# Start phase: whole-input loading into idle buffers, split DMA issue queues, and the first three norms' squares and sums pulled ahead of the first feed-forward

A Trainium2 kernel in raw Bass, reviewed for correctness before it was run.

## The reference

~~~python
import math
import jax, jax.numpy as jnp
from jax import lax
import numpy as np
D_MODEL = 1024
BATCH = 1
SEQ = 1024
DEPTH = 1
DEC_BATCH = 8
DEC_SEQ = 8
PAST_LEN = 8192
PAGE_SIZE = 128
D_MIX = D_MODEL
POOL_WIDTH = D_MIX // 2
POOL_WINDOWS = (2, 4, 8, 16)
N_POOL_GROUPS = len(POOL_WINDOWS)
POOL_GROUP = POOL_WIDTH // N_POOL_GROUPS
POOL_BUF = max(POOL_WINDOWS) - 1
GLA_WIDTH = D_MIX - POOL_WIDTH
GLA_HEADS = 4
GLA_HEAD_V = GLA_WIDTH // GLA_HEADS
GLA_HEAD_K = GLA_HEAD_V // 2
GLA_KEY = GLA_HEADS * GLA_HEAD_K
GLA_GATE_RANK = 16
GLA_GATE_NORM = 16.0
GLA_CHUNK = 64
IN_SIZES = (POOL_WIDTH, GLA_KEY, GLA_KEY, GLA_WIDTH, GLA_GATE_RANK, GLA_WIDTH)
D_IN = sum(IN_SIZES)
D_FF = 2816
N_ADA = 9
EPS = 1e-6
kernel_name = "hymba_pool_gla_macaron_adaln_step"
def rms_norm(x, g):
    x32 = x.astype(jnp.float32)
    y = x32 * lax.rsqrt(jnp.mean(x32 * x32, axis=-1, keepdims=True) + EPS)
    return (y * g.astype(jnp.float32)).astype(x.dtype)
def modulate(h, shift, scale):
    return h * (1 + scale) + shift
def swiglu(h, w_up, w_down):
    g, u = jnp.split(h @ w_up, 2, axis=-1)
    return (jax.nn.silu(g) * u) @ w_down
def split_in(proj):
    outs, off = [], 0
    for s in IN_SIZES:
        outs.append(proj[..., off:off + s])
        off += s
    return outs
def pool_mixer(u, buf, pos0, w_pool, pool_scale):
    B, T, P = u.shape
    ext = jnp.concatenate([buf.astype(u.dtype), u], axis=1).astype(jnp.float32)
    cs = jnp.concatenate([jnp.zeros((B, 1, P), jnp.float32), jnp.cumsum(ext, axis=1)], axis=1)
    pos = pos0 + jnp.arange(T, dtype=jnp.int32)
    cur = ext[:, POOL_BUF:, :]
    outs = []
    for g, w in enumerate(POOL_WINDOWS):
        lo, hi = g * POOL_GROUP, (g + 1) * POOL_GROUP
        win = cs[:, POOL_BUF + 1:POOL_BUF + 1 + T, lo:hi] - cs[:, POOL_BUF + 1 - w:POOL_BUF + 1 - w + T, lo:hi]
        cnt = jnp.minimum(pos + 1, w).astype(jnp.float32)[None, :, None]
        p = win / cnt - cur[:, :, lo:hi]
        outs.append(p @ w_pool[g].astype(jnp.float32))
    z = jnp.concatenate(outs, axis=-1) * pool_scale.astype(jnp.float32)
    new_buf = ext[:, -POOL_BUF:, :]
    return z.astype(u.dtype), new_buf
def gla_mixer(q, k, v, log_a, S0):
    B, T, H, dk = q.shape
    C = math.gcd(T, GLA_CHUNK)
    N = T // C
    def blk(t):
        return t.reshape(B, N, C, H, t.shape[-1]).transpose(0, 3, 1, 2, 4)
    q, k, v, log_a = blk(q), blk(k), blk(v), blk(log_a)
    b = jnp.cumsum(log_a, axis=3)
    b_last = b[:, :, :, -1:, :]
    q_in = q * jnp.exp(b) * (dk ** -0.5)
    k_in = k * jnp.exp(-b)
    k_dec = k * jnp.exp(b_last - b)
    mask = jnp.tril(jnp.ones((C, C), dtype=bool))
    att = jnp.where(mask, jnp.einsum('bhncd,bhnsd->bhncs', q_in, k_in), 0.0)
    o = jnp.einsum('bhncs,bhnse->bhnce', att, v)
    upd = jnp.einsum('bhnsd,bhnse->bhnde', k_dec, v)
    decay = jnp.exp(b_last[:, :, :, 0, :])
    def step(S, xs):
        dec, u = xs
        return dec[..., None] * S + u, S
    S_fin, S_prev = lax.scan(step, S0, (jnp.moveaxis(decay, 2, 0), jnp.moveaxis(upd, 2, 0)))
    S_prev = jnp.moveaxis(S_prev, 0, 2)
    o = o + jnp.einsum('bhncd,bhnde->bhnce', q_in, S_prev)
    o = o.transpose(0, 2, 3, 1, 4).reshape(B, T, H, v.shape[-1])
    return o, S_fin
def layer(x, c, pool_buf, gla_S, pos0, ln1, ln_mix, ln2, w_ada, b_ada, w_f1_up, w_f1_down,
          w_in, w_gk2, b_gk2, w_pool, pool_scale, gla_norm, w_out, w_f2_up, w_f2_down):
    B, T, _ = x.shape
    ada = jax.nn.silu(c) @ w_ada + b_ada
    sh1, sc1, g1, shm, scm, gm, sh2, sc2, g2 = [a[:, None, :] for a in jnp.split(ada, N_ADA, axis=-1)]
    h = modulate(rms_norm(x, ln1), sh1, sc1)
    x = x + 0.5 * g1 * swiglu(h, w_f1_up, w_f1_down)
    h = modulate(rms_norm(x, ln_mix), shm, scm)
    u, q, k, v, glr, og = split_in(h @ w_in)
    z_pool, new_buf = pool_mixer(u, pool_buf, pos0, w_pool, pool_scale)
    log_a = jax.nn.log_sigmoid((glr @ w_gk2 + b_gk2).astype(jnp.float32)) / GLA_GATE_NORM
    f32 = jnp.float32
    o, S_new = gla_mixer(q.reshape(B, T, GLA_HEADS, GLA_HEAD_K).astype(f32),
                         k.reshape(B, T, GLA_HEADS, GLA_HEAD_K).astype(f32),
                         v.reshape(B, T, GLA_HEADS, GLA_HEAD_V).astype(f32),
                         log_a.reshape(B, T, GLA_HEADS, GLA_HEAD_K),
                         gla_S.astype(f32))
    o = rms_norm(o, gla_norm).reshape(B, T, GLA_WIDTH) * jax.nn.silu(og.astype(f32))
    mix = jnp.concatenate([z_pool, o.astype(x.dtype)], axis=-1) @ w_out
    x = x + gm * mix
    h = modulate(rms_norm(x, ln2), sh2, sc2)
    x = x + 0.5 * g2 * swiglu(h, w_f2_up, w_f2_down)
    return x, new_buf.astype(x.dtype), S_new.astype(x.dtype)
def setup_inputs(seed: int = 0) -> dict:
    key = jax.random.key(seed)
    ks = jax.random.split(key, 24)
    def nrm(k, shape, scale=1.0):
        return jax.random.normal(k, shape, jnp.float32) * scale
    return {
        "x_prompt": nrm(ks[0], (BATCH, SEQ, D_MODEL)),
        "x_sample": nrm(ks[1], (DEC_BATCH, DEC_SEQ, D_MODEL)),
        "state_pool": nrm(ks[2], (DEPTH, DEC_BATCH, POOL_BUF, POOL_WIDTH)),
        "state_gla": nrm(ks[3], (DEPTH, DEC_BATCH, GLA_HEADS, GLA_HEAD_K, GLA_HEAD_V), 0.5),
        "c_prompt": nrm(ks[4], (BATCH, D_MODEL)),
        "c_sample": nrm(ks[5], (DEC_BATCH, D_MODEL)),
        "ln_ffn1": 1.0 + nrm(ks[6], (DEPTH, D_MODEL), 0.05),
        "ln_mix": 1.0 + nrm(ks[7], (DEPTH, D_MODEL), 0.05),
        "ln_ffn2": 1.0 + nrm(ks[8], (DEPTH, D_MODEL), 0.05),
        "w_ada": nrm(ks[9], (DEPTH, D_MODEL, N_ADA * D_MODEL), 0.5 * D_MODEL ** -0.5),
        "b_ada": nrm(ks[10], (DEPTH, N_ADA * D_MODEL), 0.01),
        "w_ffn1_up": nrm(ks[11], (DEPTH, D_MODEL, 2 * D_FF), D_MODEL ** -0.5),
        "w_ffn1_down": nrm(ks[12], (DEPTH, D_FF, D_MODEL), D_FF ** -0.5),
        "w_in": nrm(ks[13], (DEPTH, D_MODEL, D_IN), D_MODEL ** -0.5),
        "w_gk2": nrm(ks[14], (DEPTH, GLA_GATE_RANK, GLA_KEY), GLA_GATE_RANK ** -0.5),
        "b_gk2": nrm(ks[15], (DEPTH, GLA_KEY), 0.1),
        "w_pool": nrm(ks[16], (DEPTH, N_POOL_GROUPS, POOL_GROUP, POOL_GROUP), POOL_GROUP ** -0.5),
        "pool_scale": 1.0 + nrm(ks[17], (DEPTH, POOL_WIDTH), 0.1),
        "gla_norm": 1.0 + nrm(ks[18], (DEPTH, GLA_HEAD_V), 0.05),
        "w_out": nrm(ks[19], (DEPTH, D_MIX, D_MODEL), D_MIX ** -0.5),
        "w_ffn2_up": nrm(ks[20], (DEPTH, D_MODEL, 2 * D_FF), D_MODEL ** -0.5),
        "w_ffn2_down": nrm(ks[21], (DEPTH, D_FF, D_MODEL), D_FF ** -0.5),
        "ln_final": 1.0 + nrm(ks[22], (D_MODEL,), 0.05),
    }
def reference(x_prompt, x_sample, state_pool, state_gla, c_prompt, c_sample,
              ln_ffn1, ln_mix, ln_ffn2, w_ada, b_ada, w_ffn1_up, w_ffn1_down,
              w_in, w_gk2, b_gk2, w_pool, pool_scale, gla_norm, w_out,
              w_ffn2_up, w_ffn2_down, ln_final):
    bp = x_prompt.shape[0]
    xp, xs = x_prompt, x_sample
    pool_p, gla_p, pool_s, gla_s = [], [], [], []
    for l in range(DEPTH):
        w = (ln_ffn1[l], ln_mix[l], ln_ffn2[l], w_ada[l], b_ada[l], w_ffn1_up[l], w_ffn1_down[l],
             w_in[l], w_gk2[l], b_gk2[l], w_pool[l], pool_scale[l], gla_norm[l], w_out[l],
             w_ffn2_up[l], w_ffn2_down[l])
        buf0 = jnp.zeros((bp, POOL_BUF, POOL_WIDTH), xp.dtype)
        S0 = jnp.zeros((bp, GLA_HEADS, GLA_HEAD_K, GLA_HEAD_V), jnp.float32)
        xp, nb_p, ns_p = layer(xp, c_prompt, buf0, S0, 0, *w)
        xs, nb_s, ns_s = layer(xs, c_sample, state_pool[l], state_gla[l], PAST_LEN, *w)
        pool_p.append(nb_p); gla_p.append(ns_p); pool_s.append(nb_s); gla_s.append(ns_s)
    y_prompt = rms_norm(xp, ln_final)
    y_sample = rms_norm(xs, ln_final)
    new_pool_prompt = jnp.stack(pool_p)
    new_gla_prompt = jnp.stack(gla_p)
    new_pool_sample = jnp.stack(pool_s)
    new_gla_sample = jnp.stack(gla_s)
    return (y_prompt, y_sample, new_pool_prompt, new_gla_prompt, new_pool_sample, new_gla_sample)
_drawn_inputs = setup_inputs
def setup_inputs(seed=0):
    import zlib
    import numpy as np
    out = dict(_drawn_inputs(seed))
    spreads = {}
    factors = {'ln_ffn1': 5.772, 'ln_ffn2': 8.0, 'pool_scale': 9.245, 'gla_norm': 25.813}
    for name, (base, spread) in spreads.items():
        noise = np.random.default_rng([zlib.crc32(name.encode()), seed]).standard_normal(out[name].shape)
        drawn = base * np.exp(spread * noise) if base else spread * noise
        out[name] = __import__('jax').numpy.asarray(drawn.astype(out[name].dtype))
    for name, factor in factors.items():
        out[name] = (out[name] * factor).astype(out[name].dtype)
    return out
~~~

## The kernel before

This version passed the check below.

Parts that the change does not touch are left out, as marked.

~~~python
from contextlib import ExitStack
import numpy as np
import concourse.bass as bass
from concourse import mybir
F32 = mybir.dt.float32
F32R = mybir.dt.float32r
U32 = mybir.dt.uint32
ALU = mybir.AluOpType
ACT = mybir.ActivationFunctionType
P = 128
D = 1024
KT = D // P
SEQ = 1024
NSEQ, TSEQ = 8, 8
NS = NSEQ * TSEQ
TOK = SEQ + NS
F = 2816
NF = F // P
FB = 2
NB = NF // FB
CH0 = (0, 384, 768)
CHN = (384, 384, 320)
NC = 3
CMAX = 384
LASTP = CHN[2] - NS
HEADS, DK, DV = 4, 64, 128
GC = 64
PW = (2, 4, 8, 16)
HALO = 15
EW = HALO + LASTP + NSEQ * (HALO + TSEQ)
SB = HALO + LASTP
SW = HALO + TSEQ
EPS = 1e-6
NADA = 9
AU = 512
NAU = NADA * D // AU
AU_FIRST = NAU - NB
V_U, V_Q, V_K, V_V, V_GLR, V_OG = 0, 512, 768, 1024, 1536, 1552
PROJ = ([("glr", 0, V_GLR)] + [("k", j, V_K + P * j) for j in range(2)] + [("q", j, V_Q + P * j) for j in range(2)]
        + [("v", j, V_V + P * j) for j in range(4)] + [("u", j, V_U + P * j) for j in range(4)]
        + [("og", j, V_OG + P * j) for j in range(4)])
NPROJ = len(PROJ)
NORM5 = (2, 0, 1)
UPC = NPROJ + KT
IDX = {(kind, j): i for i, (kind, j, _) in enumerate(PROJ)}
RING = 6
W_F1, W_MIX, W_F2 = 0, NB * 6, NB * 6 + NC * UPC
NWS = 3
NXIN = 3
PAIRS = (3, 3, 2)
R_BADA, R_LN1, R_LNM, R_LN2, R_BGK, R_PS, R_GN, R_END = 0, 72, 80, 88, 96, 98, 102, 103
C_ID, C_RM, C_RATIO, C_CM, C_SM, C_SEQ, C_SEL, C_END = 0, 128, 576, 636, 700, 764, 772, 782
def constants():
    c = np.zeros((P, C_END), np.float32)
    c[:, C_ID:C_ID + P] = np.eye(P)
    c[:, C_RM:C_RM + CMAX] = (np.arange(CMAX) % GC != 0)
    c[:, C_RM + CMAX:C_RM + CMAX + NS] = (np.arange(NS) % TSEQ != 0)
    for g, w in enumerate(PW):
        c[:, C_RATIO + HALO * g:C_RATIO + HALO * (g + 1)] = w / np.minimum(np.arange(HALO) + 1, w)
    s, t = np.arange(P)[:, None] % GC, np.arange(GC)[None]
    c[:, C_CM:C_CM + GC] = s <= t
# ... lines 62 to 78 left out
def program(nc, i, o):
    es = ExitStack()
    def sem(name):
        return es.enter_context(nc.semaphore(name))
    def sb(name, shape, dt=F32, ctx=es):
        return ctx.enter_context(nc.sbuf_tensor(name, shape, dt))
    with es:
# ... lines 86 to 96 left out
        coef = sb("coef", [P, 3, KT, 9])
        def tb(k):
            return tmp[:, k * CMAX:(k + 1) * CMAX]
        with ExitStack() as ffn:
# ... lines 101 to 103 left out
            al = sb("al", [P, FB, TOK], F32R, ffn)
            with ExitStack() as first:
                aws = sb("aws", [P, 2, AU], F32, first)
                csT = sb("csT", [P, KT, 32], F32, first)
                aev = sb("aev", [P, AU], F32, first)
            with ExitStack() as last:
                lnf = sb("lnf", [P, D], F32, last)
                rsf = sb("rsf", [P, 9, 8], F32, last)
        with ExitStack() as start:
            xin = sb("xin", [P, NXIN, D], F32, start)
            vin = sb("vin", [R_END, P], F32, start)
            cin = sb("cin", [9, D], F32, start)
            ai2 = sb("ai2", [P, AU_FIRST - 4, KT, AU], F32, start)
        with ExitStack() as end:
            yst = sb("yst", [P, 2, D], F32, end)
        with ExitStack() as mix:
# ... lines 120 to 125 left out
            E = sb("E", [P, 4, EW], F32, mix)
            attS = sb("attS", [P, 4, P], F32, mix)
            S = sb("S", [P, 3, 2, DV], F32, mix)
# ... lines 129 to 133 left out
            TA = sb("TA", [P, EW], F32, mix)
            TB = sb("TB", [P, EW], F32, mix)
            wp = sb("wp", [P, 4, P], F32, mix)
            wg = sb("wg", [16, 2 * P], F32, mix)
            halo = sb("halo", [P, 4, HALO], F32, mix)
            vtmp = sb("vtmp", [P, CMAX], F32, mix)
            bl = sb("bl", [P, 2, 12], F32, mix)
            dec = sb("dec", [P, 2, 12], F32, mix)
        glr = vtmp
        kx = t1[0:NS, :, :].rearrange("p j n -> p (j n)")
        ps = [es.enter_context(nc.psum_tensor(f"bank{b}", [P, 512], F32)) for b in range(8)]
        s_x = [sem(f"x_loaded{k}") for k in range(NXIN)]; s_ai = [sem(f"first_ada_weights{k}") for k in range(AU_FIRST)]
        s_small = sem("small_loaded"); s_ones = sem("ones_set")
        s_tr = sem("pe_start_transposes"); s_trev = sem("start_transposes_copied")
        s_cs = sem("silu_c_ready")
        s_aw = [sem(f"ada_weights_loaded{k}") for k in range(2)]
        s_apc = sem("ada_piece_used"); s_apf = sem("first_ada_sums"); s_asel = sem("ada_selected"); s_aevc = sem("ada_sums_copied")
        s_ada = sem("ada_unit_stored"); s_coef = sem("norm_coefficients")
        s_ws = [sem(f"weight_loaded{k}") for k in range(NWS)]
        s_whi = sem("weight_high"); s_wsp = sem("weight_split")
        s_up = [sem("up_done1"), sem("up_done2")]; s_down = [sem("down_done1"), sem("down_done2")]
# ... lines 155 to 173 left out
        s_ft = sem("final_turned"); s_fsq = sem("final_squares"); s_fl = sem("final_mean"); s_fy = sem("final_rsqrt"); s_fo = sem("final_scaled")
        s_out = [sem("y_stored0"), sem("y_stored1")]; s_lnf = sem("ln_final_loaded"); s_cp = sem("pool_rows_passed")
        block = es.enter_context(nc.Block())
        ident = cst[:, C_ID:C_ID + P]
        def sample_rows(g):
            return E[:, g, SB:SB + NSEQ * SW].rearrange("p (s w) -> p s w", w=SW)
        def sample_u(g):
            return sample_rows(g)[:, :, HALO:SW]
        def seqs(ap):
            return ap.rearrange("p (s t) -> p s t", t=TSEQ)
        def norm_bank(q):
            return ps[7] if q >= 3 else ps[4]
        def cols(w, c0):
            return w[:, c0:c0 + P].rearrange("(k p) n -> p k n", p=P)
        def unit_of(u, first):
            return (u % FB, u // FB) if first else divmod(u, NC)
        def ada_unit(u):
            return i["w_ada"][:, AU * u:AU * (u + 1)].rearrange("(k p) n -> p k n", p=P)
        @block.sync
        def _(sp):
            sp.dma_start(cst[:, :], i["const"]).then_inc(s_small, 16)
            sp.dma_start(cin[0:1, :], i["c_prompt"]).then_inc(s_small, 16)
            sp.dma_start(cin[1:9, :], i["c_sample"]).then_inc(s_small, 16)
            for name, r, n in (("b_ada", R_BADA, 72), ("ln_ffn1", R_LN1, 8), ("ln_mix", R_LNM, 8), ("ln_ffn2", R_LN2, 8),
                               ("b_gk2", R_BGK, 2), ("pool_scale", R_PS, 4), ("gla_norm", R_GN, 1)):
                sp.dma_start(vin[r:r + n, :], i[name].rearrange("a (r p) -> (a r) p", p=P)).then_inc(s_small, 16)
            for t in range(NXIN):
                sp.dma_start(xin[:, t, :], i["x_prompt"][0, P * t:P * (t + 1), :]).then_inc(s_x[t], 16)
            for u in range(4):
                sp.dma_start(ai[:, u, :, :], ada_unit(u)).then_inc(s_ai[u], 16)
            for u in range(4, AU_FIRST):
                sp.dma_start(ai2[:, u - 4, :, :], ada_unit(u)).then_inc(s_ai[u], 16)
            sp.dma_start(o["pool_s"][0, :, 0:HALO - TSEQ, :], i["state_pool"][0, :, TSEQ:HALO, :]).then_inc(s_cp, 16)
            def load_w(n, slot, src, trip=0):
                if not isinstance(n, int) or n >= NWS:
                    sp.wait_ge(s_wsp, n - NWS + 1)
                sp.dma_start(ws[:, slot, :].rearrange("p (k n) -> p k n", n=P) if len(src.shape) == 3 else ws[:, slot, :],
                             src).then_inc(s_ws[slot], 16)
            def load_ada(n, slot, src):
                if not isinstance(n, int) or n >= 2:
                    sp.wait_ge(s_apc, n - 1)
                sp.dma_start(aws[:, slot, :], src).then_inc(s_aw[slot], 16)
            def ffn_tiles(up, down, base, b, adas=None):
                srcs = []
                for f in range(FB):
                    for half in range(2):
                        c0 = b * (FB * P) + (F * half + P * f)
                        srcs.append(up[:, bass.ds(c0, P)].rearrange("(k p) n -> p k n", p=P))
                for f in range(FB):
                    srcs.append(down[bass.ds(b * (FB * P) + P * f, P), :])
                for t, src in enumerate(srcs):
                    load_w(b * 6 + (base + t), (base + t) % NWS, src)
                if adas is not None:
                    for k in range(KT):
                        load_ada(b * KT + k, k % 2,
                                 i["w_ada"][P * k:P * (k + 1), bass.ds(b * AU + AU_FIRST * AU, AU)])
            ffn_tiles(i["w_ffn1_up"], i["w_ffn1_down"], W_F1, 0, True)
            with sp.Fori(1, NB) as b:
                ffn_tiles(i["w_ffn1_up"], i["w_ffn1_down"], W_F1, b, True)
            for c in range(NC):
                for u in range(UPC):
                    n = W_MIX + UPC * c + u
                    src = cols(i["w_in"], PROJ[u][2]) if u < NPROJ else cols(i["w_out"], P * (u - NPROJ))
                    load_w(n, n % NWS, src)
                    if c == 0 and u == 0:
                        sp.wait_ge(s_down[0], 24 * NB)
                        sp.wait_ge(s_act[0], 6 * NB)
                        sp.dma_start(wg[:, :], i["w_gk2"]).then_inc(m_ld, 16)
                        sp.dma_start(wp[:, :, :], i["w_pool"].rearrange("g p n -> p g n")).then_inc(m_ld, 16)
                        sp.dma_start(rows[0:NSEQ * HALO, :], i["state_pool"].rearrange("a b r d -> (a b r) d")).then_inc(m_ld, 16)
                        for j in range(2):
                            sp.dma_start(S0[:, j, :, :], i["state_gla"][0, :, 2 * j:2 * j + 2, :, :]
                                         .rearrange("s h d e -> (h d) s e")).then_inc(m_ld, 16)
                    if c == 2 and u == UPC - 1:
                        sp.wait_ge(m_uc, 1)
                        sp.dma_start(o["pool_p"][0, 0, :, :], rows[0:HALO, :]).then_inc(m_ust, 16)
                        sp.wait_ge(m_uc, 2)
                        sp.dma_start(o["pool_s"][0, :, HALO - TSEQ:HALO, :], rows[NS:2 * NS, :]).then_inc(m_ust, 16)
                        sp.wait_ge(g_s, 16)
                        for j in range(2):
# ... lines 254 to 265 left out
            for t in range(9):
# ... lines 267 to 269 left out
                else:
                    sp.dma_start(o["y_s"].rearrange("b t d -> (b t) d"), yst[0:NS, t % 2, :]).then_inc(s_out[t % 2], 16)
            sp.wait_ge(s_out[0], 16 * 5)
            sp.wait_ge(s_out[1], 16 * 4)
            sp.wait_ge(m_ust, 32)
            sp.wait_ge(m_st, 64)
            sp.wait_ge(s_cp, 16)
        @block.tensor
        def _(pe):
            def split_product(out, w_hi, w_lo, x_hi, x_lo, depth):
# ... lines 280 to 282 left out
                return mm
            def ada_rows(bank, k, w):
                q = k % 4
                return pe.matmul(bank[32 * q:32 * q + 32, :], csT[:, k, :], w, start=(k < 4), stop=(k >= 4))
            def ada_piece(n, k, slot):
                pe.wait_ge(s_aw[slot], n * 64 + 16 * (k // 2 + 1))
                ada_rows(ps[7], k, aws[:, slot, :]).then_inc(s_apc, 1)
            def ada_select(bank):
                for a in range(4):
                    mm = pe.matmul(bank[:, 10 * a:10 * a + 10], aev[:, P * a:P * (a + 1)], cst[:, C_SEL:C_SEL + 10],
                                   start=True, stop=True)
                mm.then_inc(s_asel, 1)
            def ones_sum(q, n):
                pe.wait_ge(n_add, KT * (q + 1))
                if q:
                    pe.wait_ge(n_v, q)
                pe.matmul(norm_bank(q)[:, 0:n], ones[:, :], tb(2)[:, 0:n], start=True, stop=True).then_inc(n_ss, 1)
            def ffn(which, base, b, q0, adas, first, last):
                whi = lambda s: (lambda k: wh[:, s, P * k:P * (k + 1)])
                wlo = lambda s: (lambda k: wl[:, s, P * k:P * (k + 1)])
                for u in range(3 * FB):
                    f, c = unit_of(u, first)
                    sl = slice(CH0[c], CH0[c] + CHN[c])
                    if first and f == 0:
                        pe.wait_ge(n_lo, KT * (q0 + c + 1))
                    if c == 0:
                        pe.wait_ge(s_wsp, b * 6 + (base + 2 * f + 2))
                    if not (first and u < 2):
                        pe.wait_ge(s_a[which], b * 6 + (u - 1))
                    for half in range(2):
                        bank = ps[2 * (u % 2) + half][:, 0:CHN[c]]
                        s = 2 * f + half
                        mm = split_product(bank, whi(s), wlo(s), lambda k: hh[:, k, sl], lambda k: hl[:, k, sl], KT)
                    mm.then_inc(s_up[which], 1)
                    if first and (which, u) in ((0, 0), (0, 2), (1, 0)):
                        c = 2 if which else u // 2 + 1
                        ones_sum(q0 + c, CHN[c])
                    if adas:
                        if u < 4:
                            if u == 0:
                                pe.wait_ge(s_ada, b + AU_FIRST)
                            ada_piece(b, 2 * u, 0)
                            ada_piece(b, 2 * u + 1, 1)
                pe.wait_ge(s_wsp, b * 6 + (base + 6))
                for c in range(NC):
                    sl = slice(CH0[c], CH0[c] + CHN[c])
                    pe.wait_ge(s_act[which], b * 6 + (4 + c))
                    for m in range(KT):
# ... lines 331 to 338 left out
                    if adas and c == 0:
                        pe.wait_ge(s_aevc, b + (AU_FIRST + 1))
                        ada_select(ps[7])
                    if which == 0 and last and c == 1:
# ... lines 343 to 347 left out
            def final_turn(t):
# ... lines 349 to 354 left out
                for k in range(KT):
                    mm = pe.transpose(ps[2 * (t % 2) + k // 4][0:w, P * (k % 4):P * (k % 4 + 1)], xT[:, k, P * t:P * t + w], ident)
                mm.then_inc(s_ft, 1)
            pe.wait_ge(s_small, 16 * 10)
            pe.transpose(ps[0][:, 0:R_END], vin[:, :], cst[0:R_END, C_ID:C_ID + R_END]).then_inc(s_tr, 1)
            for k in range(KT):
                mm = pe.transpose(ps[1][:, 9 * k:9 * k + 9], cin[:, P * k:P * (k + 1)], cst[0:9, C_ID:C_ID + 9])
            mm.then_inc(s_tr, 1)
            for t in range(9):
                pe.wait_ge(s_x[t % NXIN], 16 * (t // NXIN + 1))
                n = P if t < 8 else NS
                for a in range(2):
                    bank = 2 + (2 * t + a) % 4
                    if 2 * t + a >= 4:
                        pe.wait_ge(s_trev, 2 * t + a - 3)
                    for k in range(4):
                        mm = pe.transpose(ps[bank][:, n * k:n * k + n], xin[0:n, t % NXIN, P * (4 * a + k):P * (4 * a + k + 1)],
                                          cst[0:n, C_ID:C_ID + n])
                    mm.then_inc(s_tr, 1)
            pe.wait_ge(s_cs, 2)
            pe.wait_ge(s_ones, 1)
            for u in range(AU_FIRST + 1):
                if u < AU_FIRST:
                    pe.wait_ge(s_ai[u], 16)
                    if u >= 2:
                        pe.wait_ge(s_aevc, u - 1)
                    for k in range(KT):
                        mm = ada_rows(ps[6 + u % 2], k, ai[:, u, k, :] if u < 4 else ai2[:, u - 4, k, :])
                    mm.then_inc(s_apf, 1)
                if u == 1:
                    pe.wait_ge(s_trev, 18)
                    ones_sum(0, CHN[0])
                if u:
                    pe.wait_ge(s_aevc, u)
                    if u >= 2:
                        pe.wait_ge(s_ada, u - 1)
                    ada_select(ps[5])
            ffn(0, W_F1, 0, 0, True, True, False)
            with pe.Fori(1, NB - 1) as b:
                ffn(0, W_F1, b, 0, True, False, False)
            ffn(0, W_F1, NB - 1, 0, True, False, True)
            pe.wait_ge(s_ada, NAU)
            pe.wait_ge(s_xacc[0], 24 * NB)
            pe.wait_ge(m_ld, 16 * 5)
            for c in range(NC):
                n = CHN[c]
                sl = slice(CH0[c], CH0[c] + n)
                tiles = PAIRS[c] + (c == 2)
                def unit(u):
# ... lines 404 to 426 left out
                for u in range(NPROJ):
# ... lines 428 to 437 left out
                    if u == 3:
                        pe.wait_ge(m_ev, NPROJ * c + 1)
                        if c == 0:
                            pe.wait_ge(n_v, 5)
                        if c == 2:
                            pe.wait_ge(m_bufc, 1)
                        for j in range(2):
                            pe.matmul(ps[6 + j][:, 0:n], wg[:, P * j:P * (j + 1)], glr[0:16, 0:n],
                                      start=True, stop=True).then_inc(m_gk, 1)
                    if 6 <= u < 10:
                        turn_v(u - 6)
                    if c == 2 and u == 14:
                        pe.wait_ge(n_v, 5 + c + 1)
                        pe.wait_ge(m_ev, NPROJ * c + IDX["u", 3] + 1)
                        pe.wait_ge(m_vc, 4 * (c + 1))
# ... lines 453 to 473 left out
                for p in range(tiles):
# ... lines 475 to 522 left out
                    if t:
                        pe.wait_ge(g_w, t)
                    pe.matmul(ps[7][:, 0:4 * w], ones[:, :], tmp[:, 0:4 * w], start=True, stop=True).then_inc(g_ss, 1)
                    if t == 8:
                        for s in range(NSEQ):
# ... lines 528 to 554 left out
        def _(act):
            step = Steps(act, s_acts)
            def split_hi(n, slot, dst):
                if isinstance(n, int):
                    act.wait_ge(s_ws[slot], 16 * (n // NWS + 1))
                else:
                    act.wait_ge(s_ws[slot], n[0] * 32 + 16 * (n[1] // NWS + 1))
                act.activation(dst, ws[:, slot, :], ACT.Copy).then_inc(s_whi, 1)
            def norm_squares(q, c):
                n = CHN[c]
                for k in range(KT):
                    if k >= 2:
                        act.wait_ge(n_add, KT * q + k - 1)
                    elif q:
                        act.wait_ge(n_lo, KT * q)
                    act.activation(tb(k % 2)[:, 0:n], xT[:, k, CH0[c]:CH0[c] + n], ACT.Square).then_inc(n_sq, 1)
            def norm_rsqrt(q, c):
                n = CHN[c]
                act.wait_ge(n_ss, q + 1)
                step(act.activation(tb(0)[:, 0:n], norm_bank(q)[:, 0:n], ACT.Ln, scale=1.0 / D, bias=EPS))
                act.activation(tb(1)[:, 0:n], tb(0)[:, 0:n], ACT.Exp, scale=-0.5).then_inc(n_y, 1)
            def norm_high(q, c, k_from, k_to):
                n = CHN[c]
                sh = ada[:, (0, 3 * KT, 6 * KT)[q // 3]:(KT, 4 * KT, 7 * KT)[q // 3], :]
                m = n if c < 2 else LASTP
                for k in range(k_from, k_to):
                    act.wait_ge(n_yk, KT * q + k + 1)
                    ins = act.activation(hh[:, k, CH0[c]:CH0[c] + m], tb(3 + k % 2)[:, 0:m], ACT.Identity, bias=sh[:, k, 0:1])
                    if c == 2:
                        ins = act.activation(hh[:, k, SEQ:TOK], tb(3 + k % 2)[:, m:n], ACT.Copy)
                    ins.then_inc(n_hi, 1)
            def norm(q, c):
                norm_squares(q, c)
                norm_rsqrt(q, c)
                norm_high(q, c, 0, KT)
            def ffn(which, base, b, first, last):
                for u in range(3 * FB):
                    f, c = unit_of(u, first)
                    if first and which == 0 and u == 2:
                        norm(2, 2)
                    n = CHN[c]
                    act.wait_ge(s_up[which], b * 6 + (u + 1))
                    if not (first and u == 0):
                        act.wait_ge(s_a[which], b * 6 + u)
                    act.activation(tb(6)[:, 0:n], ps[2 * (u % 2)][:, 0:n], ACT.Silu).then_inc(s_silu[which], 1)
                    act.wait_ge(s_a[which], b * 6 + (u + 1))
                    act.activation(ah[:, f, CH0[c]:CH0[c] + n], tb(7)[:, 0:n], ACT.Copy).then_inc(s_ahi[which], 1)
                    if u == 0:
                        if not first:
                            act.wait_ge(s_down[which], b * 24)
                        for t in (4, 5):
                            split_hi((b * 1, base + t) if not isinstance(b, int) else b * 6 + base + t, t % 3, wh[:, t, :])
                    if u == (4 if first else 3) and not last:
                        for t in (0, 1):
                            split_hi((b, base + 6 + t) if not isinstance(b, int) else b * 6 + base + 6 + t, t % 3, wh[:, t, :])
                if not last:
                    for t in (2, 3):
                        split_hi((b, base + 6 + t) if not isinstance(b, int) else b * 6 + base + 6 + t, t % 3, wh[:, t, :])
            for t in range(NXIN, 9):
                act.wait_ge(s_tr, 2 + 2 * (t - NXIN + 1))
                src = i["x_prompt"][0, P * t:P * (t + 1), :] if t < 8 else i["x_sample"].rearrange("b t d -> (b t) d")
                act.dma_start(xin[0:P if t < 8 else NS, t % NXIN, :], src).then_inc(s_x[t % NXIN], 16)
            act.wait_ge(s_tr, 2)
            act.wait_ge(s_cs, 1)
            act.activation(csT[:, :, 0:9], ps[1][:, 0:9 * KT].rearrange("p (k s) -> p k s", s=9), ACT.Silu).then_inc(s_cs, 1)
            act.wait_ge(s_trev, 18)
            norm_squares(0, 0)
            norm_rsqrt(0, 0)
            act.wait_ge(s_apf, 4)
            norm_high(0, 0, 0, KT)
            act.wait_ge(s_tr, 20)
            act.wait_ge(s_apf, AU_FIRST)
            for t in range(4):
                split_hi(t, t % NWS, wh[:, t, :])
            norm(1, 1)
            ffn(0, W_F1, 0, True, False)
            with act.Fori(1, NB - 1) as b:
                ffn(0, W_F1, b, False, False)
            ffn(0, W_F1, NB - 1, False, True)
            act.wait_ge(s_xacc[0], 24 * (NB - 1) + KT)
            norm(3, 0)
            act.wait_ge(s_down[0], 24 * NB)
            for g in range(2):
                split_hi(W_MIX + g, g % NWS, mwh[:, g, :])
            for c in range(NC):
                n = CHN[c]
                tiles = PAIRS[c] + (c == 2)
                for u in range(UPC):
                    g = UPC * c + u
                    if u == NPROJ:
                        for p in range(tiles):
# ... lines 646 to 653 left out
                            step(act.activation(tmp[:, 512:512 + 4 * w], ps[7][:, 0:4 * w], ACT.Ln, scale=1.0 / DV, bias=EPS))
                            act.activation(tmp[:, 1024:1024 + 4 * w], tmp[:, 512:512 + 4 * w], ACT.Exp, scale=-0.5).then_inc(g_y, 1)
                            act.wait_ge(g_f, t + 1)
                            for a in range(2):
# ... lines 658 to 669 left out
                    if u < NPROJ:
                        kind, j, _ = PROJ[u]
                        bank = ps[u % RING]
                        if kind == "glr":
                            if c:
                                act.wait_ge(m_vt, 4 * c)
                            act.activation(glr[0:16, 0:n], bank[0:16, 0:n], ACT.Copy).then_inc(m_ev, 1)
                        elif kind == "k":
                            act.activation(ks[:, j, 0:n], bank[:, 0:n], ACT.Copy).then_inc(m_ev, 1)
                        elif kind == "q":
                            act.activation(qs[:, j, 0:n], bank[:, 0:n], ACT.Copy).then_inc(m_ev, 1)
                        elif kind == "v":
                            if j == 0:
                                act.wait_ge(m_gk, 2 * (c + 1))
                            else:
                                act.wait_ge(m_vt, 4 * c + j)
                            act.activation(vtmp[:, 0:n], bank[:, 0:n], ACT.Copy).then_inc(m_ev, 1)
                        elif kind == "u":
                            m = n if c < 2 else LASTP
# ... lines 689 to 696 left out
                        else:
                            act.activation(og[:, j, 0:n], bank[:, 0:n], ACT.Silu).then_inc(m_ev, 1)
                    if c == 0 and u == 0:
                        act.wait_ge(s_xacc[0], 24 * (NB - 1) + KT * 2)
# ... lines 701 to 731 left out
                    if u == NPROJ - 1:
                        for gg in range(4):
                            m = n
                            act.wait_ge(m_z, 4 * c + gg + 1)
                            act.activation(hh[:, gg, CH0[c]:CH0[c] + n], ps[gg][:, 0:n], ACT.Copy, scale=vec[:, R_PS + gg:R_PS + gg + 1]).then_inc(m_zh, 1)
            act.wait_ge(m_x, KT * NC)
            norm(8, 2)
# ... lines 739 to 751 left out
        def _(gp):
            gp.memset(csT[:, :, :], 0.0).then_inc(s_cs, 1)
            gp.memset(ones[:, :], 1.0).then_inc(s_ones, 1)
            def norm(q, c):
                n = CHN[c]
                if q:
                    gp.wait_ge(n_ss, q)
                for k in range(KT):
                    gp.wait_ge(n_sq, KT * q + k + 1)
                    if k == 0:
                        gp.tensor_copy(tb(2)[:, 0:n], tb(0)[:, 0:n]).then_inc(n_add, 1)
                    else:
                        gp.wait_ge(n_add, KT * q + k)
                        gp.tensor_tensor(tb(2)[:, 0:n], tb(2)[:, 0:n], tb(k % 2)[:, 0:n], ALU.add).then_inc(n_add, 1)
            for q in range(5):
                norm(q, q % 3)
            gp.wait_ge(s_down[0], 24 * NB)
            gp.wait_ge(s_act[0], 6 * NB)
            gp.wait_ge(m_unit, 1)
            gp.memset(attS[:, :, :], 0.0).then_inc(m_init, 1)
            gp.memset(S[:, 0, :, :], 0.0).then_inc(m_init, 1)
            step = Steps(gp, s_pool)
            step(gp.memset(halo[:, :, :], 0.0))
            for c in range(NC):
                m = CHN[c] if c < 2 else LASTP
                W = HALO + m if c < 2 else EW
                if c == 2:
                    gp.wait_ge(m_bufc, 1)
                for g in range(4):
                    gp.wait_ge(m_ev, NPROJ * c + IDX["u", g] + 1)
                    step(gp.tensor_copy(E[:, g, 0:HALO], halo[:, g, :]))
                    if c < 2:
                        step(gp.tensor_copy(halo[:, g, :], E[:, g, m:m + HALO]))
                    if g or c:
                        gp.wait_ge(m_p, 4 * c + g)
                    lo = 0
                    for k in range(g + 1):
# ... lines 789 to 802 left out
        def _(dve):
# ... lines 804 to 807 left out
            def half_gain(v):
                a = ada[:, v * KT:(v + 1) * KT, :]
                step(dve.tensor_scalar(a, a, 0.5, None, ALU.mult))
            def split_lo(n, slot, dst, high):
                dve.wait_ge(s_whi, n + 1)
                dve.tensor_tensor(dst, ws[:, slot, :], high.bitcast(F32), ALU.subtract).then_inc(s_wsp, 1)
            def norm(q, c, part):
                n = CHN[c]
                m = n if c < 2 else LASTP
# ... lines 817 to 851 left out
            def norm_factor(q, n, v, t3, R):
# ... lines 853 to 858 left out
                step(dve.scalar_tensor_tensor(out=t3, in0=t3, scalar=-0.5, in1=v, op0=ALU.mult, op1=ALU.mult))
                dve.scalar_tensor_tensor(out=R, in0=t3, scalar=1.5, in1=y, op0=ALU.add, op1=ALU.mult).then_inc(n_v, 1)
                dve.wait_ge(n_v, q + 1)
            def add_residual(bank, k, c, gain, done):
                m = CHN[c] if c < 2 else LASTP
                xs = xT[:, k, CH0[c]:CH0[c] + m]
# ... lines 865 to 870 left out
                ins.then_inc(done, 1)
            def ada_sums(bank):
                dve.tensor_copy(aev[:, :], bank[:, :]).then_inc(s_aevc, 1)
            def ada_store(n, bank):
                dve.wait_ge(s_asel, n + 1)
                dve.tensor_tensor(ada[:, bass.ds(n * 4, 4), :], bank[:, 0:40].rearrange("p (a s) -> p a s", s=10)[:, :, 0:9],
                                  vec[:, bass.ds(n * 4, 4)].unsqueeze(2).broadcast_to([P, 4, 9]), ALU.add).then_inc(s_ada, 1)
            def ffn(which, base, b, gain, first, last, adas):
                if not first:
                    dve.wait_ge(s_xacc[which], b * 24)
                for u in range(3 * FB):
# ... lines 882 to 886 left out
                    if not (first and u == 0):
                        dve.wait_ge(s_act[which], b * 6 + u)
                    dve.tensor_tensor(tb(7)[:, 0:n], tb(6)[:, 0:n], ps[2 * (u % 2) + 1][:, 0:n], ALU.mult).then_inc(s_a[which], 1)
                    dve.wait_ge(s_ahi[which], b * 6 + (u + 1))
                    dve.tensor_tensor(al[:, f, CH0[c]:CH0[c] + n], tb(7)[:, 0:n], ah[:, f, CH0[c]:CH0[c] + n].bitcast(F32),
# ... lines 892 to 922 left out
            def final(t):
# ... lines 924 to 937 left out
                ins.then_inc(s_fo, 1)
            def ffn_all(which, base, gain, adas):
                ffn(which, base, 0, gain, True, False, adas)
                for_samples = (NB - 2)
# ... lines 942 to 946 left out
            def core(c, tiles):
                for p in range(tiles):
# ... lines 949 to 1001 left out
                    if t == 8:
                        for s in range(NSEQ):
                            if s >= 2:
                                dve.wait_ge(g_su, s - 1)
                            dve.tensor_scalar(kx[:, 256 * (s % 2):256 * (s % 2 + 1)], kdT[0:NS, :],
                                              cst[0:NS, C_SEQ + s:C_SEQ + s + 1], None, ALU.mult).then_inc(g_kx, 1)
                            if s:
                                sample_state(s - 1)
                        sample_state(NSEQ - 1)
            def sample_state(s):
                dve.wait_ge(g_su, s + 1)
                for j in range(2):
                    ins = dve.scalar_tensor_tensor(out=S0[:, j, s, :], in0=S0[:, j, s, :], scalar=dec[:, j, 4 + s:5 + s],
                                                   in1=ps[4 + s % 2][:, P * j:P * (j + 1)], op0=ALU.mult, op1=ALU.add)
                ins.then_inc(g_s0, 1)
            dve.wait_ge(s_tr, 1)
            step(dve.tensor_copy(vec[:, 0:R_END], ps[0][:, 0:R_END]))
            for t in range(9):
                n = P if t < 8 else NS
                for a in range(2):
                    dve.wait_ge(s_tr, 3 + 2 * t + a)
                    dve.tensor_copy(xT[:, 4 * a:4 * a + 4, P * t:P * t + n],
                                    ps[2 + (2 * t + a) % 4][:, 0:4 * n].rearrange("p (k n) -> p k n", k=4)).then_inc(s_trev, 1)
            for u in range(AU_FIRST):
                dve.wait_ge(s_apf, u + 1)
                if u:
                    dve.wait_ge(s_asel, u)
                ada_sums(ps[6 + u % 2])
                ada_store(u, ps[5])
                if u == 0:
                    norm(0, 0, 0)
                if u == 3:
                    dve.wait_ge(s_ada, 4)
                    norm_coef(0, 1, R_LN1)
                if u >= 3:
                    for part in range(3 * u - 8, 3 * u - 5):
                        if part < 10:
                            norm(0, 0, part)
            dve.wait_ge(s_ada, AU_FIRST)
            half_gain(2)
            for t in range(4):
                split_lo(t, t % NWS, wl[:, t, :], wh[:, t, :])
            norm_all(1, 1)
            ffn_all(0, W_F1, 2 * KT, True)
# ... lines 1046 to 1048 left out
            for c in range(NC):
# ... lines 1050 to 1057 left out
                for u in range(UPC):
# ... lines 1059 to 1132 left out
                    if c == 2 and u == 14:
                        dve.wait_ge(m_ut, 1)
                        dve.tensor_copy(rows[0:HALO, :], ps[6][0:HALO, :]).then_inc(m_uc, 1)
                        dve.wait_ge(m_ut, 2)
                        dve.tensor_copy(rows[NS:2 * NS, :], ps[7][0:NS, :]).then_inc(m_uc, 1)
                    if 14 <= u < NPROJ:
                        for gg in ((0,), (1,), (2, 3))[u - 14]:
                            dve.wait_ge(m_win, 4 * c + gg + 1)
                            W = HALO + m if c < 2 else EW
                            T = (TA, TB)[gg % 2]
# ... lines 1143 to 1158 left out
_INS = ("x_prompt", "x_sample", "state_pool", "state_gla", "c_prompt", "c_sample", "ln_ffn1", "ln_mix", "ln_ffn2", "w_ada", "b_ada",
        "w_ffn1_up", "w_ffn1_down", "w_in", "w_gk2", "b_gk2", "w_pool", "pool_scale", "gla_norm", "w_out", "w_ffn2_up",
        "w_ffn2_down", "ln_final")
_LAYER = ("w_ada", "w_ffn1_up", "w_ffn1_down", "w_in", "w_gk2", "w_pool", "w_out", "w_ffn2_up", "w_ffn2_down")
_OUTS = (("y_p", (1, SEQ, D)), ("y_s", (NSEQ, TSEQ, D)), ("pool_p", (1, 1, HALO, 512)), ("gla_p", (1, 1, HEADS, DK, DV)),
         ("pool_s", (1, NSEQ, HALO, 512)), ("gla_s", (1, NSEQ, HEADS, DK, DV)))
def kernel(**inputs):
# ... lines 1166 to 1169 left out
    for name in _INS + ("const",):
# ... lines 1171 to 1174 left out
        i[name] = nc.dram_tensor(f"in_{name}", a.shape, F32, kind="ExternalInput").ap()
    for name, shape in _OUTS:
        o[name] = nc.dram_tensor(f"out_{name}", shape, F32, kind="ExternalOutput").ap()
# ... lines 1178 to 1181 left out
~~~

## The change

The nine row tiles of x are loaded at once instead of through a three-slot ring. Three go to `xin`, three to the idle weight staging `ws` and three to the idle scratch `tmp`, and the small vectors load from the scalar queue in parallel. The sums of squares for all three token chunks are computed while the first modulation units run, each in its own PSUM bank, so the first feed-forward no longer stops for them. The squares move to `tb(6)` and `tb(7)`, and the modulation units move to banks 7, 3 and 2 to make room.

~~~diff
--- before.py
+++ after.py
@@ -45,9 +45,9 @@
 IDX = {(kind, j): i for i, (kind, j, _) in enumerate(PROJ)}
 RING = 6
 W_F1, W_MIX, W_F2 = 0, NB * 6, NB * 6 + NC * UPC
 NWS = 3
-NXIN = 3
+NX = 9
 PAIRS = (3, 3, 2)
 R_BADA, R_LN1, R_LNM, R_LN2, R_BGK, R_PS, R_GN, R_END = 0, 72, 80, 88, 96, 98, 102, 103
 C_ID, C_RM, C_RATIO, C_CM, C_SM, C_SEQ, C_SEL, C_END = 0, 128, 576, 636, 700, 764, 772, 782
 def constants():
@@ -109,9 +109,9 @@
             with ExitStack() as last:
                 lnf = sb("lnf", [P, D], F32, last)
                 rsf = sb("rsf", [P, 9, 8], F32, last)
         with ExitStack() as start:
-            xin = sb("xin", [P, NXIN, D], F32, start)
+            xin = sb("xin", [P, NX // 3, D], F32, start)
             vin = sb("vin", [R_END, P], F32, start)
             cin = sb("cin", [9, D], F32, start)
             ai2 = sb("ai2", [P, AU_FIRST - 4, KT, AU], F32, start)
         with ExitStack() as end:
@@ -141,9 +141,9 @@
             dec = sb("dec", [P, 2, 12], F32, mix)
         glr = vtmp
         kx = t1[0:NS, :, :].rearrange("p j n -> p (j n)")
         ps = [es.enter_context(nc.psum_tensor(f"bank{b}", [P, 512], F32)) for b in range(8)]
-        s_x = [sem(f"x_loaded{k}") for k in range(NXIN)]; s_ai = [sem(f"first_ada_weights{k}") for k in range(AU_FIRST)]
+        s_x = [sem(f"x_loaded{k}") for k in range(NX)]; s_ai = [sem(f"first_ada_weights{k}") for k in range(AU_FIRST)]
         s_small = sem("small_loaded"); s_ones = sem("ones_set")
         s_tr = sem("pe_start_transposes"); s_trev = sem("start_transposes_copied")
         s_cs = sem("silu_c_ready")
         s_aw = [sem(f"ada_weights_loaded{k}") for k in range(2)]
@@ -181,9 +181,15 @@
             return sample_rows(g)[:, :, HALO:SW]
         def seqs(ap):
             return ap.rearrange("p (s t) -> p s t", t=TSEQ)
         def norm_bank(q):
-            return ps[7] if q >= 3 else ps[4]
+            return ps[7] if q >= 3 else ps[4 + q]
+        def x_rows(t):
+            if t < 3:
+                return xin[:, t, :]
+            return ws[:, t - 3, :] if t < 6 else tmp[:, D * (t - 6):D * (t - 5)]
+        def square(q, k):
+            return tb((6 if q < 3 else 0) + k % 2)
         def cols(w, c0):
             return w[:, c0:c0 + P].rearrange("(k p) n -> p k n", p=P)
         def unit_of(u, first):
             return (u % FB, u // FB) if first else divmod(u, NC)
@@ -191,21 +197,14 @@
             return i["w_ada"][:, AU * u:AU * (u + 1)].rearrange("(k p) n -> p k n", p=P)
         @block.sync
         def _(sp):
             sp.dma_start(cst[:, :], i["const"]).then_inc(s_small, 16)
-            sp.dma_start(cin[0:1, :], i["c_prompt"]).then_inc(s_small, 16)
-            sp.dma_start(cin[1:9, :], i["c_sample"]).then_inc(s_small, 16)
-            for name, r, n in (("b_ada", R_BADA, 72), ("ln_ffn1", R_LN1, 8), ("ln_mix", R_LNM, 8), ("ln_ffn2", R_LN2, 8),
-                               ("b_gk2", R_BGK, 2), ("pool_scale", R_PS, 4), ("gla_norm", R_GN, 1)):
-                sp.dma_start(vin[r:r + n, :], i[name].rearrange("a (r p) -> (a r) p", p=P)).then_inc(s_small, 16)
-            for t in range(NXIN):
-                sp.dma_start(xin[:, t, :], i["x_prompt"][0, P * t:P * (t + 1), :]).then_inc(s_x[t], 16)
+            for t in range(NX):
+                src = i["x_prompt"][0, P * t:P * (t + 1), :] if t < 8 else i["x_sample"].rearrange("b t d -> (b t) d")
+                sp.dma_start(x_rows(t)[0:P if t < 8 else NS, :], src).then_inc(s_x[t], 16)
             for u in range(4):
                 sp.dma_start(ai[:, u, :, :], ada_unit(u)).then_inc(s_ai[u], 16)
-            for u in range(4, AU_FIRST):
-                sp.dma_start(ai2[:, u - 4, :, :], ada_unit(u)).then_inc(s_ai[u], 16)
-            sp.dma_start(o["pool_s"][0, :, 0:HALO - TSEQ, :], i["state_pool"][0, :, TSEQ:HALO, :]).then_inc(s_cp, 16)
-            def load_w(n, slot, src, trip=0):
+            def load_w(n, slot, src):
                 if not isinstance(n, int) or n >= NWS:
                     sp.wait_ge(s_wsp, n - NWS + 1)
                 sp.dma_start(ws[:, slot, :].rearrange("p (k n) -> p k n", n=P) if len(src.shape) == 3 else ws[:, slot, :],
                              src).then_inc(s_ws[slot], 16)
@@ -222,13 +221,18 @@
                 for f in range(FB):
                     srcs.append(down[bass.ds(b * (FB * P) + P * f, P), :])
                 for t, src in enumerate(srcs):
                     load_w(b * 6 + (base + t), (base + t) % NWS, src)
+                    if adas == "start" and t == NWS - 1:
+                        for u in range(4, AU_FIRST):
+                            sp.dma_start(ai2[:, u - 4, :, :], ada_unit(u)).then_inc(s_ai[u], 16)
+                        sp.dma_start(o["pool_s"][0, :, 0:HALO - TSEQ, :], i["state_pool"][0, :, TSEQ:HALO, :]).then_inc(s_cp, 16)
                 if adas is not None:
                     for k in range(KT):
                         load_ada(b * KT + k, k % 2,
                                  i["w_ada"][P * k:P * (k + 1), bass.ds(b * AU + AU_FIRST * AU, AU)])
-            ffn_tiles(i["w_ffn1_up"], i["w_ffn1_down"], W_F1, 0, True)
+            sp.wait_ge(s_tr, 2 + 2 * 6)
+            ffn_tiles(i["w_ffn1_up"], i["w_ffn1_down"], W_F1, 0, "start")
             with sp.Fori(1, NB) as b:
                 ffn_tiles(i["w_ffn1_up"], i["w_ffn1_down"], W_F1, b, True)
             for c in range(NC):
                 for u in range(UPC):
@@ -293,9 +297,9 @@
                                    start=True, stop=True)
                 mm.then_inc(s_asel, 1)
             def ones_sum(q, n):
                 pe.wait_ge(n_add, KT * (q + 1))
-                if q:
+                if q >= 4:
                     pe.wait_ge(n_v, q)
                 pe.matmul(norm_bank(q)[:, 0:n], ones[:, :], tb(2)[:, 0:n], start=True, stop=True).then_inc(n_ss, 1)
             def ffn(which, base, b, q0, adas, first, last):
                 whi = lambda s: (lambda k: wh[:, s, P * k:P * (k + 1)])
@@ -313,11 +317,10 @@
                         bank = ps[2 * (u % 2) + half][:, 0:CHN[c]]
                         s = 2 * f + half
                         mm = split_product(bank, whi(s), wlo(s), lambda k: hh[:, k, sl], lambda k: hl[:, k, sl], KT)
                     mm.then_inc(s_up[which], 1)
-                    if first and (which, u) in ((0, 0), (0, 2), (1, 0)):
-                        c = 2 if which else u // 2 + 1
-                        ones_sum(q0 + c, CHN[c])
+                    if first and which == 1 and u == 0:
+                        ones_sum(q0 + 2, CHN[2])
                     if adas:
                         if u < 4:
                             if u == 0:
                                 pe.wait_ge(s_ada, b + AU_FIRST)
@@ -359,37 +362,37 @@
             pe.transpose(ps[0][:, 0:R_END], vin[:, :], cst[0:R_END, C_ID:C_ID + R_END]).then_inc(s_tr, 1)
             for k in range(KT):
                 mm = pe.transpose(ps[1][:, 9 * k:9 * k + 9], cin[:, P * k:P * (k + 1)], cst[0:9, C_ID:C_ID + 9])
             mm.then_inc(s_tr, 1)
-            for t in range(9):
-                pe.wait_ge(s_x[t % NXIN], 16 * (t // NXIN + 1))
+            for t in range(NX):
+                pe.wait_ge(s_x[t], 16)
                 n = P if t < 8 else NS
                 for a in range(2):
                     bank = 2 + (2 * t + a) % 4
                     if 2 * t + a >= 4:
                         pe.wait_ge(s_trev, 2 * t + a - 3)
                     for k in range(4):
-                        mm = pe.transpose(ps[bank][:, n * k:n * k + n], xin[0:n, t % NXIN, P * (4 * a + k):P * (4 * a + k + 1)],
+                        mm = pe.transpose(ps[bank][:, n * k:n * k + n], x_rows(t)[0:n, P * (4 * a + k):P * (4 * a + k + 1)],
                                           cst[0:n, C_ID:C_ID + n])
                     mm.then_inc(s_tr, 1)
             pe.wait_ge(s_cs, 2)
             pe.wait_ge(s_ones, 1)
+            pe.wait_ge(s_trev, 2 * NX)
             for u in range(AU_FIRST + 1):
                 if u < AU_FIRST:
                     pe.wait_ge(s_ai[u], 16)
                     if u >= 2:
                         pe.wait_ge(s_aevc, u - 1)
                     for k in range(KT):
-                        mm = ada_rows(ps[6 + u % 2], k, ai[:, u, k, :] if u < 4 else ai2[:, u - 4, k, :])
+                        mm = ada_rows(ps[7 - 4 * (u % 2)], k, ai[:, u, k, :] if u < 4 else ai2[:, u - 4, k, :])
                     mm.then_inc(s_apf, 1)
-                if u == 1:
-                    pe.wait_ge(s_trev, 18)
-                    ones_sum(0, CHN[0])
+                if u in (2, 3, 4):
+                    ones_sum(u - 2, CHN[u - 2])
                 if u:
                     pe.wait_ge(s_aevc, u)
                     if u >= 2:
                         pe.wait_ge(s_ada, u - 1)
-                    ada_select(ps[5])
+                    ada_select(ps[2])
             ffn(0, W_F1, 0, 0, True, True, False)
             with pe.Fori(1, NB - 1) as b:
                 ffn(0, W_F1, b, 0, True, False, False)
             ffn(0, W_F1, NB - 1, 0, True, False, True)
@@ -562,16 +565,18 @@
                 act.activation(dst, ws[:, slot, :], ACT.Copy).then_inc(s_whi, 1)
             def norm_squares(q, c):
                 n = CHN[c]
                 for k in range(KT):
-                    if k >= 2:
+                    if k >= 2 or 0 < q < 3:
                         act.wait_ge(n_add, KT * q + k - 1)
                     elif q:
                         act.wait_ge(n_lo, KT * q)
-                    act.activation(tb(k % 2)[:, 0:n], xT[:, k, CH0[c]:CH0[c] + n], ACT.Square).then_inc(n_sq, 1)
+                    act.activation(square(q, k)[:, 0:n], xT[:, k, CH0[c]:CH0[c] + n], ACT.Square).then_inc(n_sq, 1)
             def norm_rsqrt(q, c):
                 n = CHN[c]
                 act.wait_ge(n_ss, q + 1)
+                if 0 < q < 3:
+                    act.wait_ge(n_v, q)
                 step(act.activation(tb(0)[:, 0:n], norm_bank(q)[:, 0:n], ACT.Ln, scale=1.0 / D, bias=EPS))
                 act.activation(tb(1)[:, 0:n], tb(0)[:, 0:n], ACT.Exp, scale=-0.5).then_inc(n_y, 1)
             def norm_high(q, c, k_from, k_to):
                 n = CHN[c]
@@ -590,9 +595,10 @@
             def ffn(which, base, b, first, last):
                 for u in range(3 * FB):
                     f, c = unit_of(u, first)
                     if first and which == 0 and u == 2:
-                        norm(2, 2)
+                        norm_rsqrt(2, 2)
+                        norm_high(2, 2, 0, KT)
                     n = CHN[c]
                     act.wait_ge(s_up[which], b * 6 + (u + 1))
                     if not (first and u == 0):
                         act.wait_ge(s_a[which], b * 6 + u)
@@ -609,25 +615,30 @@
                             split_hi((b, base + 6 + t) if not isinstance(b, int) else b * 6 + base + 6 + t, t % 3, wh[:, t, :])
                 if not last:
                     for t in (2, 3):
                         split_hi((b, base + 6 + t) if not isinstance(b, int) else b * 6 + base + 6 + t, t % 3, wh[:, t, :])
-            for t in range(NXIN, 9):
-                act.wait_ge(s_tr, 2 + 2 * (t - NXIN + 1))
-                src = i["x_prompt"][0, P * t:P * (t + 1), :] if t < 8 else i["x_sample"].rearrange("b t d -> (b t) d")
-                act.dma_start(xin[0:P if t < 8 else NS, t % NXIN, :], src).then_inc(s_x[t % NXIN], 16)
+            act.dma_start(cin[0:1, :], i["c_prompt"]).then_inc(s_small, 16)
+            act.dma_start(cin[1:9, :], i["c_sample"]).then_inc(s_small, 16)
+            for name, r, n in (("b_ada", R_BADA, 72), ("ln_ffn1", R_LN1, 8), ("ln_mix", R_LNM, 8), ("ln_ffn2", R_LN2, 8),
+                               ("b_gk2", R_BGK, 2), ("pool_scale", R_PS, 4), ("gla_norm", R_GN, 1)):
+                act.dma_start(vin[r:r + n, :], i[name].rearrange("a (r p) -> (a r) p", p=P)).then_inc(s_small, 16)
             act.wait_ge(s_tr, 2)
             act.wait_ge(s_cs, 1)
             act.activation(csT[:, :, 0:9], ps[1][:, 0:9 * KT].rearrange("p (k s) -> p k s", s=9), ACT.Silu).then_inc(s_cs, 1)
-            act.wait_ge(s_trev, 18)
+            act.wait_ge(s_trev, 2 * NX)
             norm_squares(0, 0)
+            norm_squares(1, 1)
             norm_rsqrt(0, 0)
+            norm_squares(2, 2)
             act.wait_ge(s_apf, 4)
             norm_high(0, 0, 0, KT)
-            act.wait_ge(s_tr, 20)
+            act.wait_ge(s_tr, 2 + 2 * NX)
             act.wait_ge(s_apf, AU_FIRST)
             for t in range(4):
                 split_hi(t, t % NWS, wh[:, t, :])
-            norm(1, 1)
+            norm_rsqrt(1, 1)
+            norm_high(1, 1, 0, KT)
+            act.wait_ge(n_add, 3 * KT)
             ffn(0, W_F1, 0, True, False)
             with act.Fori(1, NB - 1) as b:
                 ffn(0, W_F1, b, False, False)
             ffn(0, W_F1, NB - 1, False, True)
@@ -758,12 +769,12 @@
                     gp.wait_ge(n_ss, q)
                 for k in range(KT):
                     gp.wait_ge(n_sq, KT * q + k + 1)
                     if k == 0:
-                        gp.tensor_copy(tb(2)[:, 0:n], tb(0)[:, 0:n]).then_inc(n_add, 1)
+                        gp.tensor_copy(tb(2)[:, 0:n], square(q, 0)[:, 0:n]).then_inc(n_add, 1)
                     else:
                         gp.wait_ge(n_add, KT * q + k)
-                        gp.tensor_tensor(tb(2)[:, 0:n], tb(2)[:, 0:n], tb(k % 2)[:, 0:n], ALU.add).then_inc(n_add, 1)
+                        gp.tensor_tensor(tb(2)[:, 0:n], tb(2)[:, 0:n], square(q, k)[:, 0:n], ALU.add).then_inc(n_add, 1)
             for q in range(5):
                 norm(q, q % 3)
             gp.wait_ge(s_down[0], 24 * NB)
             gp.wait_ge(s_act[0], 6 * NB)
@@ -1015,9 +1026,9 @@
                                                    in1=ps[4 + s % 2][:, P * j:P * (j + 1)], op0=ALU.mult, op1=ALU.add)
                 ins.then_inc(g_s0, 1)
             dve.wait_ge(s_tr, 1)
             step(dve.tensor_copy(vec[:, 0:R_END], ps[0][:, 0:R_END]))
-            for t in range(9):
+            for t in range(NX):
                 n = P if t < 8 else NS
                 for a in range(2):
                     dve.wait_ge(s_tr, 3 + 2 * t + a)
                     dve.tensor_copy(xT[:, 4 * a:4 * a + 4, P * t:P * t + n],
@@ -1025,11 +1036,11 @@
             for u in range(AU_FIRST):
                 dve.wait_ge(s_apf, u + 1)
                 if u:
                     dve.wait_ge(s_asel, u)
-                ada_sums(ps[6 + u % 2])
-                ada_store(u, ps[5])
-                if u == 0:
+                ada_sums(ps[7 - 4 * (u % 2)])
+                ada_store(u, ps[2])
+                if u == 2:
                     norm(0, 0, 0)
                 if u == 3:
                     dve.wait_ge(s_ada, 4)
                     norm_coef(0, 1, R_LN1)
~~~

## The check

The check is the build for the chip, then a run in the instruction-level simulator with its race detector on. The run must end, and the outputs must be finite and agree with the reference within bounds. The ways it can end:

A. it passes
B. a data race: two accesses to the same memory (SBUF, PSUM or DRAM) that nothing orders, a PSUM bank conflict among them
C. a semaphore race: a wait that different increments can meet, or an increment or clear that is not ordered with a wait and can change what the wait sees
D. deadlock or hang: instructions wait on each other for ever, whether the build finds the cycle, the simulator stops, or the run times out
E. NaN or inf turns up in an output or on the way
F. wrong values: finite, but they differ from the reference by more than the check allows
G. a read of memory that was never written or still holds another tile's data, or an access out of bounds
H. the build refuses the kernel: no space, an operand or instruction that the hardware rules do not allow, or a check of the builder such as low-precision accumulation
I. the chip stops the program with an error

## The review, before the run

**Reused SBUF for x.**
- `tb(7)` ends at 8·384 = 3072, and three rows of D need 3·1024 = 3072, so tiles 6–8 fit `tmp` if it ends there.
- Tile 8 loads 64 rows and is read as `[0:n]` with n = 64.
- Tiles 3–5 in `ws` are released by `sp.wait_ge(s_tr, 2 + 2 * 6)`. Two start transposes plus two per tile make 14 after tile 5, so the first weight load cannot overwrite unread rows.
- `tmp` is next written by the squares, after `act.wait_ge(s_trev, 2 * NX)`. The Pool engine follows through `n_sq`.

**Load counts.** `s_small` gets 1 on SP and 2+7 on ACT, which is 10, and PE waits for 160. Each x tile has its own semaphore.

**SP order.** `load_w(3)` waits for `s_wsp` ≥ 1, which needs `s_ada` = 7 and so `ai2`. The `ai2` loads are issued after t = 2, before that wait, so there is no cycle.

**PSUM banks.** The Trainium skill's PSUM page says two engines on one bank and quadrant at once is an error.
- Banks 2–5 held the x transposes. PE now waits for `s_trev` 18 before any modulation unit.
- Units alternate between banks 7 and 3. Each reuse waits for `s_aevc` ≥ u−1.
- Selections in bank 2 wait for `s_ada` ≥ u−1.
- Up unit 1 writes banks 2 and 3 only after `pe.wait_ge(s_ada, b + AU_FIRST)` in unit 0.
- Norm sums use banks 4, 5 and 6, one each, so dropping the `n_v` wait for q < 3 is sound. q = 3 is the first norm in bank 7.
- Down products start at `s_act` ≥ 4. ACT evaluates the third norm's rsqrt before up unit 2, so that ACT read precedes them; the hidden DVE norm call should sit at the same unit.

**Squares ring.** For q = 1, k = 0 overwrites `tb(6)` after `n_add` ≥ 7, when q = 0's k = 6 has been read. k = 1 waits for 8 and k = 2 for 9. q = 2 follows the same rule. Before Silu takes `tb(6)`, `act.wait_ge(n_add, 3 * KT)` covers the last Pool read, and DVE inherits that through `s_silu`.

**Progress.**
- PE u=2 needs `s_aevc` 1, then sum 0 needs `n_add` 8, which needs nothing from DVE beyond the transposes.
- That sum lets Pool start chunk 1. ACT finishes those squares and then does rsqrt 0.
- PE u=3 needs `n_add` 16. Its selection releases `ada_store(2)`, and then DVE runs `norm(0, 0, 0)`.
- PE u=4 needs `n_add` 24. ACT issues those squares before `norm_high(0, …)`, so they do not wait for DVE's products.
- The remaining selections follow and no cycle appears.

**`tb(0)` and `tb(1)`.** Rsqrt 1 and 2 overwrite the Ln scratch and y. The new `act.wait_ge(n_v, q)` covers DVE's reads of y in `norm_factor`, and ACT has also passed every `n_yk` of the previous norm.

**Overlays.** `hh` appears to share memory with `ai`, and its writer still waits for `s_apf` 4. `wh` appears to overlay `xin`, `vin`, `cin` and `ai2`, and its writer still waits for `s_tr` 20 and `s_apf` 7. Tensor sizes are unchanged.

**DVE against itself.** The n_lo wait before squares 1 and 2 is gone. `dve.wait_ge(s_ada, AU_FIRST)` and the step inside `half_gain` still put DVE's earlier work in order before norm 1.

**Least trusted place.** The Pool sum in `tb(2)`. Pool may now refill it for chunk 2 once `n_ss` = 2, while DVE is in `norm_factor` of chunk 0. The old `n_lo` wait excluded that overlap. The buffers passed as `v`, `t3` and `R` are not shown. If one is `tb(2)`, `tb(6)` or `tb(7)`, it is a data race. The slot pattern (0–1 rsqrt, 3–4 products, 5 spare for the factor, 6–7 feed-forward) and Pool's explicit `n_ss` release suggest `tb(2)` is free after the matmul.

**Numerics.** The same operations run in the same order.

A 0.70, B 0.16, C 0.02, D 0.04, E 0.01, F 0.03, G 0.02, H 0.02, I 0.00.
Forecast: A.

## The result

The version passed the check.

## Which parts matter

Each of these was run through the same check:

- the change without its part at lines 629 to 1031 (from `norm(1, 1)`) of the kernel before: read memory that it had not written, or went out of bounds ("RuntimeError: Attempt to read data for psum tensor bank6 (id: 7) accessed memory that's uninitialized")

## Why

The check passed, and the race detector reported nothing. One run with a part left out decides one point. The rest is read from the code.

**Modulation banks (decided by a run).** PE now writes unit sums to `ps[7 - 4 * (u % 2)]`, so unit 0 goes to bank 7. DVE matches it with `ada_sums(ps[7 - 4 * (u % 2)])` and `ada_store(u, ps[2])`.

The run without lines 629 to 1031 put the old `ada_sums(ps[6 + u % 2])` and `ada_store(u, ps[5])` back under the new PE side. At u = 0 DVE waits for `s_apf` 1 and then copies bank 6. The start transposes use banks 0 to 5, and bank 6 first receives a sum when PE reaches u = 4. The tool said "psum tensor bank6 (id: 7) accessed memory that's uninitialized". The semaphore count was right and the bank was wrong.

That same part holds Pool's `square(q, k)` reads and ACT's split of `norm(1, 1)`. The run stopped on bank 6, so it does not show how those would fail alone.

**Reuse of banks 2 to 5.** `pe.wait_ge(s_trev, 2 * NX)` stands before the unit loop, so all 18 transpose copies are out first. Before up unit 1 takes banks 2 and 3, PE waits in unit 0 for `s_ada` to reach `AU_FIRST` = 18 − 11 = 7, so DVE has finished the last store.

**Three early sums.** `norm_bank` gives chunks 0, 1 and 2 the banks 4, 5 and 6, so `ones_sum` needs no `n_v` wait for q < 3. Pool still waits for `n_ss` ≥ q before refilling `tb(2)`, so the previous matmul has read it.

**Square buffers.** Chunks 1 and 2 wait for `n_add` ≥ 8q + k − 1. At q = 1, k = 0 this is 7, which means Pool has consumed the last even square of chunk 0.

**Order on ACT.** `norm_squares(2, 2)` comes before `norm_high(0, 0, 0, KT)`. With the two swapped, ACT would wait first in `norm_high` for `n_yk`, which the hidden DVE products appear to raise at its u = 3, after `ada_store(3)`. That store waits for the fourth selection, which PE issues at u = 4 after `ones_sum(2, ...)`. That sum waits for `n_add` 24, and so for squares that stand later in ACT's code. The result would be a deadlock (not run).

**Order on SP.** The `ai2` loads follow weight t = 2, before `load_w` 3 waits for `s_wsp` ≥ 1. DVE raises `s_wsp` only after `dve.wait_ge(s_ada, AU_FIRST)`, which needs units 4 to 6 from `ai2`. If the loads came after all six weights, SP would wait at `load_w` 3 while the loads that could free it stood later in its own code (not run).

**x rows in `ws`.** `sp.wait_ge(s_tr, 2 + 2 * 6)` holds the first weight until tiles 0 to 5 are transposed. A smaller count could let a weight land on an unread tile 5 (not run).

**Silu in `tb(6)`.** `act.wait_ge(n_add, 3 * KT)` orders it after Pool's last read. PE's wait in sum 2 already implies the same, because that sum precedes the first up product.

**Not settled.** DVE's norm body is not printed. That `tb(2)`, `tb(6)` and `tb(7)` are free while it runs rests on the clean race detector. The bank 6 failure concerns a choice of bank; no run shows which of the new waits are needed.

## On a chip

The pass says nothing of speed on the chip: the DMA page of the Trainium skill states that transfers issued from SP and ACT share the same 16 engines, so moving the small loads to ACT saves issue time only. As far as the code is printed, the PSUM rules the new bank layout relies on are held by its semaphores, but nothing shown ran on a chip.

## The review in hindsight

The forecast was right. What carried it was working out bank, buffer and progress order with numbers. The step "ACT issues those squares before `norm_high(0, …)`, so they do not wait for DVE's products" closed one possible deadlock, and the SP paragraph closed another.

There is one real omission. "Units alternate between banks 7 and 3" and "Selections in bank 2" check when a bank is reused, but never set PE's bank expression beside DVE's. The left-out run shows that this agreement is essential: with PE on the new banks and DVE on the old, DVE's wait for `s_apf` is still met and it reads a bank that nothing has written. Quoting `ada_sums(ps[7 - 4 * (u % 2)])` and `ada_store(u, ps[2])` would have closed it. Likewise, the squares ring was checked by `n_add` counts without quoting Pool's `square(q, k)` reads.

The place named as least trusted, `tb(2)`, gave no trouble. The doubt was fair, because DVE's body is not printed, and it was rightly given a modest chance.

## What to carry to other kernels

When a change moves data to another PSUM bank or buffer, put the producer's index expression beside the consumer's for the first trips. A wait that is met shows that an increment arrived, not where the producer wrote: here the `s_apf` wait was met and the read of bank 6 still found nothing written. When work is pulled ahead, also walk each engine in code order to see that no wait depends on an instruction later in the same engine's stream.
